# A change to a kernel

A Trainium2 kernel in Tile. Each change is traced through the code before it is run; then its result is given, and at the end why.

## The inputs

From the reference program:

~~~python
D_MODEL = 1024
BATCH = 1
SEQ = 512
DEPTH = 1
PLE_DIM = 256
CONV_CH = 512
CONV_WIDTH = 31
ATTN_HEADS = 4
ATTN_HD = 64
ATTN_VD = 2 * ATTN_HD
ATTN_QK = ATTN_HEADS * 2 * ATTN_HD
ATTN_W = ATTN_HEADS * ATTN_VD
POOL_CH = 512
POOL_WINDOWS = (2, 4, 8, 16)
POOL_GROUPS = 4
POOL_GC = POOL_CH // POOL_GROUPS
N_BRANCH = 3
D_FF = 4 * D_MODEL
REL_BUCKETS = 32
REL_MAX_DIST = 128
Q_BLOCK = 128
EPS = 1e-6
IN_SPLITS = (CONV_CH, CONV_CH, ATTN_QK, ATTN_QK, ATTN_W, POOL_CH, N_BRANCH * D_MODEL)
D_IN = CONV_CH * 2 + ATTN_QK * 2 + ATTN_W + POOL_CH + N_BRANCH * D_MODEL
kernel_name = "hybrid_gated_conv_diffattn_pool_block"
_drawn_inputs = setup_inputs
def setup_inputs(seed: int = 0) -> dict:
    key = jax.random.key(seed)
    ks = jax.random.split(key, 32)
    f32 = jnp.float32
    def nrm(k, shape, fan_in):
        return jax.random.normal(k, shape, f32) * (fan_in ** -0.5)
    def gain(k, shape):
        return 1.0 + 0.05 * jax.random.normal(k, shape, f32)
    def small(k, shape):
        return 0.02 * jax.random.normal(k, shape, f32)
    L = DEPTH
    return {
        "x": jax.random.normal(ks[0], (BATCH, SEQ, D_MODEL), f32),
        "p": jax.random.normal(ks[1], (DEPTH, BATCH, SEQ, PLE_DIM), f32),
        "rel_bias": 0.5 * jax.random.normal(ks[2], (REL_BUCKETS, ATTN_HEADS), f32),
        "g_pre_mix": gain(ks[3], (L, D_MODEL)),
        "w_in": nrm(ks[4], (L, D_MODEL, D_IN), D_MODEL),
        "conv_dw_w": nrm(ks[5], (L, CONV_WIDTH, 1, CONV_CH), CONV_WIDTH),
        "conv_dw_b": small(ks[6], (L, CONV_CH)),
        "conv_ln_g": gain(ks[7], (L, CONV_CH)),
        "conv_ln_b": small(ks[8], (L, CONV_CH)),
        "w_conv_out": nrm(ks[9], (L, CONV_CH, D_MODEL), CONV_CH),
        "lam_p": 0.1 * jax.random.normal(ks[10], (L, 4, ATTN_HD), f32),
        "subln_g": gain(ks[11], (L, ATTN_VD)),
        "w_attn_out": nrm(ks[12], (L, ATTN_W, D_MODEL), ATTN_W),
        "pool_w": nrm(ks[13], (L, POOL_GROUPS, POOL_GC, POOL_GC), POOL_GC),
        "pool_scale": gain(ks[14], (L, POOL_CH)),
        "w_pool_out": nrm(ks[15], (L, POOL_CH, D_MODEL), POOL_CH),
        "w_out": nrm(ks[16], (L, D_MODEL, D_MODEL), D_MODEL),
        "g_post_mix": gain(ks[17], (L, D_MODEL)),
        "g_pre_mlp": gain(ks[18], (L, D_MODEL)),
        "w_mlp_in": nrm(ks[19], (L, D_MODEL, D_FF), D_MODEL),
        "w_mlp_out": nrm(ks[20], (L, D_FF, D_MODEL), D_FF),
        "g_post_mlp": gain(ks[21], (L, D_MODEL)),
        "w_ple_proj": nrm(ks[22], (L, PLE_DIM, D_MODEL), PLE_DIM),
        "w_ple_gate": nrm(ks[23], (L, D_MODEL, D_MODEL), D_MODEL),
    }
def setup_inputs(seed=0):
    import zlib
    import numpy as np
    out = dict(_drawn_inputs(seed))
    spreads = {}
    factors = {'conv_dw_b': 3.995, 'conv_ln_g': 2.897, 'conv_ln_b': 8.0}
    for name, (base, spread) in spreads.items():
        noise = np.random.default_rng([zlib.crc32(name.encode()), seed]).standard_normal(out[name].shape)
        drawn = base * np.exp(spread * noise) if base else spread * noise
        out[name] = __import__('jax').numpy.asarray(drawn.astype(out[name].dtype))
    for name, factor in factors.items():
        out[name] = (out[name] * factor).astype(out[name].dtype)
    return out
~~~

## The kernel

This version passes the check below. Lines that stand in the diff are not repeated here, as marked.

~~~python
import math
from contextlib import ExitStack
import concourse.bass as bass
import concourse.tile as tile
from concourse import mybir
from concourse.masks import make_identity
from concourse._compat import with_exitstack
F32 = mybir.dt.float32
F32R = mybir.dt.float32r
AF = mybir.ActivationFunctionType
ALU = mybir.AluOpType
P = 128
S = 512
HALF = 256
D = 1024
KT = 8
DFF = 4096
NH = 4
CW = 31
WINDOWS = (2, 4, 8, 16)
# ... lines 21 to 27 stand in the diff
LN_G, LN_B, POOL_S = DW_B + 4, DW_B + 8, DW_B + 12
SUBLN = DW_B + 16
LAM = SUBLN + 1
CINV = LAM + 256
NPAR = CINV + 64
# ... lines 33 to 60 stand in the diff
    nc = tc.nc
    cp = ctx.enter_context(tc.tile_pool(name="cp", bufs=1))
    rawp = ctx.enter_context(tc.tile_pool(name="rawp", bufs=2))
# ... lines 64 to 73 stand in the diff
        uid[0] += 1
        return (pool or ap).tile([P, n], dt, tag=tag, name=f"{name}_{uid[0]}")
    def bank(tag="mm"):
        uid[0] += 1
        return ps.tile([P, S], F32, tag=tag, name=f"{tag}_{uid[0]}")
    def small(n, name):
        uid[0] += 1
        return sp.tile([P, n], F32, tag=f"{name}{n}", name=f"{name}_{uid[0]}", bufs=8)
    def mul_split(h, l, src, scale=1.0):
        nc.scalar.activation(out=h, in_=src, func=AF.Copy, scale=scale)
        nc.vector.scalar_tensor_tensor(out=l, in0=src, scalar=scale, in1=h.bitcast(F32),
                                       op0=ALU.mult, op1=ALU.subtract)
    def mm3(o, sh, sl, mh, ml, first, last):
        nc.tensor.matmul(out=o, lhsT=sh, rhs=mh, start=first, stop=False)
# ... lines 88 to 103 stand in the diff
    nc.sync.dma_start(out=oh_sb, in_=onehot)
    ident = cp.tile([P, P], F32, name="ident")
    make_identity(nc, ident)
    ones_col = cp.tile([P, 1], F32, name="ones_col")
    nc.vector.memset(ones_col, 1.0)
    mean_mat = cp.tile([P, P], F32, name="mean_mat")
    nc.vector.memset(mean_mat, 1.0 / S)
    neghalf = cp.tile([P, 4], F32, name="neghalf")
    nc.vector.memset(neghalf, -0.5)
    def pcol(c, n=1):
        return par_sb[:, c:c + n]
    def rstd_from(ssq, inv_n, n, name):
        c = small(n, name + "c")
        nc.vector.tensor_scalar(out=c, in0=ssq, scalar1=inv_n, scalar2=EPS, op0=ALU.mult, op1=ALU.add)
        r = small(n, name + "r")
        nc.gpsimd.tensor_tensor(out=r, in0=c, in1=neghalf[:, 0:n], op=ALU.pow)
        return r
    def rstd_pe(sq, lo, n, inv_n, rB, tag="at"):
        with tc.high_priority(offset=400):
            rstd_pe_(sq, lo, n, inv_n, rB, tag)
    def rstd_pe_(sq, lo, n, inv_n, rB, tag):
        b = bank(tag)
        for j in range(n):
            nc.tensor.matmul(out=b[:, j:j + 1], lhsT=sq[:, lo + j * P:lo + (j + 1) * P], rhs=ones_col,
                             start=True, stop=True)
        r = rstd_from(b[:, 0:n], inv_n, n, "pe")
        b2 = bank(tag)
        for j in range(n):
            nc.tensor.matmul(out=b2[:, j * P:(j + 1) * P], lhsT=r[:, j:j + 1].to_broadcast([P, P]),
                             rhs=ident, start=True, stop=True)
        nc.scalar.copy(out=rB[:, lo:lo + n * P], in_=b2[:, 0:n * P])
    scratch = {}
    def rstd_dma(sq, inv_n, name, tag="at"):
        with tc.high_priority(offset=400):
            return rstd_dma_(sq, inv_n, name, tag)
    def rstd_dma_(sq, inv_n, name, tag):
        b = bank(tag)
        nc.tensor.matmul(out=b[0:1, :], lhsT=ones_col, rhs=sq, start=True, stop=True)
        row = act_tile("row")[0:1, :]
        nc.scalar.copy(out=row, in_=b[0:1, :])
        d1 = dr.tile([1, S], F32, name=f"d1_{name}")
        d2 = dr.tile([P, 4], F32, name=f"d2_{name}")
        nc.gpsimd.dma_start(out=d1, in_=row)
        c4 = small(4, "c4")
        nc.gpsimd.dma_start(out=c4, in_=bass.AP(tensor=d1.tensor, offset=d1.offset, ap=[[4, P], [1, 4]]))
        r = rstd_from(c4, inv_n, 4, "dm")
        nc.gpsimd.dma_start(out=d2, in_=r)
        rB = act_tile("rB")
# ... lines 152 to 204 stand in the diff
        mul_split(h, l, x_t[kt], pcol(G_PRE_MIX + kt))
        xn.append((h, l))
    lam_t = cp.tile([P, 8], F32, name="lam_t")
    lam_s = cp.tile([P, 2, 64], F32, name="lam_s")
    for i in range(2):
        a0 = LAM + 128 * i
        nc.vector.tensor_tensor(out=lam_s[:, i, :], in0=pcol(a0, 64), in1=pcol(a0 + 64, 64), op=ALU.mult)
        nc.vector.reduce_sum(out=lam_t[:, i:i + 1], in_=lam_s[:, i, :], axis=mybir.AxisListType.X)
    nc.scalar.activation(out=lam_t[:, 2:4], in_=lam_t[:, 0:2], func=AF.Exp)
    nc.vector.tensor_tensor(out=lam_t[:, 4:5], in0=lam_t[:, 3:4], in1=lam_t[:, 2:3], op=ALU.subtract)
    nc.vector.tensor_scalar(out=lam_t[:, 5:6], in0=lam_t[:, 4:5], scalar1=-LAMBDA_INIT, scalar2=None, op0=ALU.add)
    neg_lam = lam_t[:, 5:6]
    sub_g = cp.tile([P, 1], F32, name="sub_g")
    nc.vector.tensor_scalar(out=sub_g, in0=pcol(SUBLN), scalar1=1.0 - LAMBDA_INIT, scalar2=None, op0=ALU.mult)
    rel_r = rawp.tile([NH, 640], F32, tag="raw", name="rel_r")
    nc.vector.memset(rel_r, NEG)
    b = bank("at")
    nc.tensor.matmul(out=b[0:NH, :], lhsT=rb_sb, rhs=oh_sb, start=True, stop=True)
    nc.scalar.copy(out=rel_r[:, 0:S], in_=b[0:NH, :])
    rel_d = dr.tile([NH, 640], F32, name="rel_d")
# ... lines 225 to 237 stand in the diff
        for b, sc in zip(bs, (ATT_SCALE, 1.0)):
            h, l = act_tile("qkh", F32R), act_tile("qkl", F32R)
            mul_split(h, l, b, sc)
            res.append((h, l))
        return res
    ATT_SCALE = 0.125
    v_hl = []
    o_hl = [None] * NH
    def load_bias(h):
        t = act_tile("bias")
        src = rep_d[h]
# ... lines 249 to 261 stand in the diff
            for ph in range(3):
                for m in range(2):
                    lhs = (qh, qh, ql)[ph][64 * m:64 * m + 64, qb * P:(qb + 1) * P]
# ... lines 265 to 283 stand in the diff
            nc.vector.tensor_tensor(out=c1, in0=rc[:, 1:2], in1=neg_lam, op=ALU.mult)
# ... lines 285 to 321 stand in the diff
    def evac_glu(bs):
        u = act_tile("u", n=S + CW - 1)
        nc.gpsimd.memset(u[:, 0:CW - 1], 0.0)
        sg = act_tile("sg")
        nc.scalar.activation(out=sg, in_=bs[1], func=AF.Sigmoid)
        nc.vector.tensor_tensor(out=u[:, CW - 1:], in0=bs[0], in1=sg, op=ALU.mult)
        return u
    def conv(ct, u):
        acc = act_tile("acc")
        w0 = DW_W + ct * CW
        nc.scalar.activation(out=acc, in_=u[:, 0:S], func=AF.Identity, scale=pcol(w0), bias=pcol(DW_B + ct))
        for k in range(1, CW):
            nc.vector.scalar_tensor_tensor(out=acc, in0=u[:, k:k + S], scalar=pcol(w0 + k), in1=acc,
                                           op0=ALU.mult, op1=ALU.add)
            yield 0.67
        c_acc[ct] = acc
    def conv_norm():
        def total(ts, name):
            t = act_tile(name)
            nc.vector.tensor_tensor(out=t, in0=ts[0], in1=ts[1], op=ALU.add)
            for z in ts[2:]:
                nc.vector.tensor_tensor(out=t, in0=t, in1=z, op=ALU.add)
            return t
        mu = bank("at")
        nc.tensor.matmul(out=mu, lhsT=mean_mat, rhs=total(c_acc, "csum"), start=True, stop=True)
        yield 1.8
        sqs = []
        for ct in range(4):
            nc.vector.tensor_tensor(out=c_acc[ct], in0=c_acc[ct], in1=mu, op=ALU.subtract)
            q = act_tile("csq")
            nc.scalar.activation(out=q, in_=c_acc[ct], func=AF.Square)
# ... lines 353 to 359 stand in the diff
            sg = act_tile("csg")
            nc.scalar.activation(out=sg, in_=a, func=AF.Sigmoid, scale=pcol(LN_G + ct), bias=pcol(LN_B + ct))
            nc.scalar.activation(out=a, in_=a, func=AF.Identity, scale=pcol(LN_G + ct), bias=pcol(LN_B + ct))
            nc.vector.tensor_tensor(out=a, in0=a, in1=sg, op=ALU.mult)
            hl = act_tile("ch", F32R), act_tile("cl", F32R)
            mul_split(*hl, a)
            c_hl[ct] = hl
            yield 1.9
    PADW = 16
    y_hl = [None] * 4
    pw_hl = []
    def evac_pool(bs):
        us = []
        for b in bs:
            u = act_tile("pu", n=PADW + S)
            nc.gpsimd.memset(u[:, 0:PADW], 0.0)
            nc.scalar.copy(out=u[:, PADW:], in_=b)
            us.append(u)
        return us
    def pool_group(g, u):
        w = WINDOWS[g]
        cur, step = u, 1
        while step < w:
            nxt = act_tile("win", n=PADW + S)
            lo = 2 * step - 1
            nc.vector.tensor_tensor(out=nxt[:, lo:], in0=cur[:, lo:], in1=cur[:, lo - step:PADW + S - step], op=ALU.add)
            cur, step = nxt, 2 * step
            yield 0.62
        d = act_tile("pd")
        nc.vector.scalar_tensor_tensor(out=d, in0=cur[:, PADW:], scalar=1.0 / w, in1=u[:, PADW:],
                                       op0=ALU.mult, op1=ALU.subtract)
        e = small(16, "pe")
        nc.vector.tensor_tensor(out=e[:, 0:w], in0=cur[:, PADW:PADW + w], in1=pcol(CINV + 16 * g, w), op=ALU.mult)
        nc.vector.tensor_tensor(out=d[:, 0:w], in0=e[:, 0:w], in1=u[:, PADW:PADW + w], op=ALU.subtract)
        h, l = act_tile("pdh", F32R), act_tile("pdl", F32R)
        mul_split(h, l, d)
        yield 1.6
        b = bank("at")
        wh, wl = pw_hl[0]
        mm3(b, wh[:, g * P:(g + 1) * P], wl[:, g * P:(g + 1) * P], h, l, True, True)
        hl = act_tile("yh", F32R), act_tile("yl", F32R)
# ... lines 401 to 448 stand in the diff
        return g
    ywt = [None]
    def y_mm(m, src):
        if m % 2 == 0:
            ywt[0] = next_chunk()
        wh, wl = ywt[0]
        b = bank()
        for kt in range(4):
            c0 = ((m % 2) * 4 + kt) * P
            mm3(b, wh[:, c0:c0 + P], wl[:, c0:c0 + P], *src[kt], kt == 0, kt == 3)
        return b
    def add_branch(m, g, b):
        with tc.high_priority(offset=300):
            if merged[m] is None:
                merged[m] = act_tile("merged")
                nc.vector.tensor_tensor(out=merged[m], in0=b, in1=g, op=ALU.mult)
            else:
# ... lines 466 to 494 stand in the diff
        hl = act_tile("mgh", F32R), act_tile("mgl", F32R)
        mul_split(*hl, merged[m])
        mg.append(hl)
    x_t = []
    for kt in range(KT):
        t = act_tile("x")
        nc.sync.dma_start(out=t, in_=xT[:, kt, :])
        x_t.append(t)
    HALVES = (slice(0, HALF), slice(HALF, S))
    def split_output(src, group, evac, done):
        cs = [next_chunk() for _ in range(4)]
        bs = [bank() for _ in range(4)]
        for kt in range(KT):
            for (wh, wl), b in zip(cs, bs):
                mm3(b, wh[:, kt * P:(kt + 1) * P], wl[:, kt * P:(kt + 1) * P], *src[kt], kt == 0, kt == KT - 1)
        for m in range(4):
            evac(m, bs[m], slice(0, S))
        cs = [next_chunk() for _ in range(4)]
        bs = [bank() for _ in range(4)]
        for hf in range(2):
            sl = HALVES[hf]
            for m in range(4):
                wh, wl = cs[m]
                for kt in range(KT):
                    mm3(bs[m][:, sl], wh[:, kt * P:(kt + 1) * P], wl[:, kt * P:(kt + 1) * P],
                        src[kt][0][:, sl], src[kt][1][:, sl], kt == 0, kt == KT - 1)
                evac(m + 4, bs[m], sl)
            done(hf)
    mix = [act_tile("mix") for _ in range(KT)]
    msum = act_tile("msum")
    def sum_squares(total, src, first, sl):
        if first:
            nc.scalar.activation(out=total[:, sl], in_=src, func=AF.Square)
        else:
            q = act_tile("sq")
            nc.scalar.activation(out=q[:, sl], in_=src, func=AF.Square)
            nc.vector.tensor_tensor(out=total[:, sl], in0=total[:, sl], in1=q[:, sl], op=ALU.add)
    def evac_mix(m, b, sl):
        sum_squares(msum, b[:, sl], m == 0, sl)
        nc.scalar.copy(out=mix[m][:, sl], in_=b[:, sl])
    xg = [(act_tile("xgh", F32R, "xn", xnp), act_tile("xgl", F32R, "xn", xnp)) for _ in range(KT)]
    mB = act_tile("mB")
    x1sum = act_tile("x1sum")
    def residual_half(hf, src, ssum, rB, gcol, xs):
        sl = HALVES[hf]
        rstd_pe(ssum, hf * HALF, 2, 1.0 / D, rB)
        for m in range(KT):
            nc.vector.scalar_tensor_tensor(out=src[m][:, sl], in0=src[m][:, sl], scalar=pcol(gcol + m),
                                           in1=rB[:, sl], op0=ALU.mult, op1=ALU.mult)
            nc.vector.tensor_tensor(out=xs[m][:, sl], in0=xs[m][:, sl], in1=src[m][:, sl], op=ALU.add)
            yield m, sl
    def mix_done(hf):
        for m, sl in residual_half(hf, mix, msum, mB, G_POST_MIX, x_t):
            mul_split(xg[m][0][:, sl], xg[m][1][:, sl], x_t[m][:, sl], pcol(G_PRE_MLP + m))
        for m in range(KT):
            sl = HALVES[hf]
            sum_squares(x1sum, x_t[m][:, sl], m == 0, sl)
    split_output(mg, None, evac_mix, mix_done)
    def side_by_side_halves(src):
        cs = [next_chunk() for _ in range(4)]
        bs = [bank() for _ in range(4)]
        for sl in HALVES:
            for kt in range(KT):
                for (wh, wl), b in zip(cs, bs):
                    mm3(b[:, sl], wh[:, kt * P:(kt + 1) * P], wl[:, kt * P:(kt + 1) * P],
                        src[kt][0][:, sl], src[kt][1][:, sl], kt == 0, kt == KT - 1)
        return bs
    def one_tile(src, tag="mm"):
        wh, wl = next_chunk()
        b = bank(tag)
        for kt in range(KT):
            mm3(b, wh[:, kt * P:(kt + 1) * P], wl[:, kt * P:(kt + 1) * P], *src[kt], kt == 0, kt == KT - 1)
        return b
    f = [act_tile("f") for _ in range(KT)]
    fsum = act_tile("fsum")
    fB = act_tile("fB")
    rB2 = [None]
    def hidden(b):
        t = act_tile("t")
        nc.vector.scalar_tensor_tensor(out=t, in0=b, scalar=0.0, in1=rB2[0], op0=ALU.max, op1=ALU.mult)
        nc.scalar.activation(out=t, in_=t, func=AF.Square)
        hl = act_tile("sh", F32R), act_tile("sl", F32R)
        mul_split(*hl, t)
        return hl
    x2 = []
    def evac_f(m, b, sl):
        nc.vector.tensor_tensor(out=f[m][:, sl], in0=f[m][:, sl], in1=b[:, sl], op=ALU.add)
        sum_squares(fsum, f[m][:, sl], m == 0, sl)
    def f_done(hf):
        if not x2:
            x2.extend((act_tile("x2h", F32R, "xn", xnp), act_tile("x2l", F32R, "xn", xnp)) for _ in range(KT))
        for m, sl in residual_half(hf, f, fsum, fB, G_POST_MLP, x_t):
            mul_split(x2[m][0][:, sl], x2[m][1][:, sl], x_t[m][:, sl])
    for quarter in range(4):
        s_hl = []
        if quarter == 0:
            bs = side_by_side_halves(xg)
            rB2[0] = rstd_dma(x1sum, 1.0 / D, "x1")
            s_hl = [hidden(b) for b in bs]
            s_hl += [hidden(one_tile(xg, "at" if i < 2 else "mm")) for i in range(4)]
        else:
            s_hl = [hidden(one_tile(xg)) for _ in range(8)]
        if quarter < 3:
            for m in range(KT):
                b = one_tile(s_hl)
                if quarter == 0:
                    nc.scalar.copy(out=f[m], in_=b)
                else:
                    nc.vector.tensor_tensor(out=f[m], in0=f[m], in1=b, op=ALU.add)
        else:
            split_output(s_hl, None, evac_f, f_done)
    proj = []
    for m in range(KT):
        t = act_tile("proj2")
        nc.sync.dma_start(out=t, in_=proj_d[m])
        proj.append(t)
    def finish(m, b, sl):
        g = act_tile("pg")
        nc.scalar.activation(out=g[:, sl], in_=b[:, sl], func=AF.Sigmoid)
        nc.vector.tensor_tensor(out=g[:, sl], in0=g[:, sl], in1=proj[m][:, sl], op=ALU.mult)
        nc.vector.tensor_tensor(out=g[:, sl], in0=g[:, sl], in1=x_t[m][:, sl], op=ALU.add)
        nc.sync.dma_start(out=out[:, m, sl], in_=g[:, sl])
    for m, b in enumerate(side_by_side_halves(x2)):
        finish(m, b, slice(0, S))
    for m in range(4, KT):
        b = one_tile(x2, "at")
        finish(m, b, slice(0, S))
def _rel_bucket(dist):
    import numpy as np
    f = np.float32
    n = np.maximum(dist, 0)
    nf = np.maximum(n, 1).astype(f)
    large = 16 + (np.log(nf / f(16)) / f(math.log(128 / 16)) * f(16)).astype(np.int32)
    return np.where(n < 16, n, np.minimum(large, 31))
def _layout(inp):
    import numpy as np
    g = {k: np.asarray(v) for k, v in inp.items()}
    f = np.float32
    def feat(a, n):
        return np.ascontiguousarray(a.T.reshape(n, P, S).transpose(1, 0, 2))
    def tiles(w):
        k, m = w.shape
        return w.reshape(k // P, P, m // P, P).transpose(2, 1, 0, 3)
    w_in = g["w_in"][0]
    cols = lambda a, n: w_in[:, a:a + n]
    m_tiles = lambda w: [t.reshape(P, -1) for t in tiles(w)]
    conv_a, conv_b = m_tiles(cols(0, 512)), m_tiles(cols(512, 512))
    q, k = m_tiles(cols(1024, 512)), m_tiles(cols(1536, 512))
    pool = m_tiles(cols(2560, 512))
    gates = m_tiles(cols(3072, 3072))
    v = cols(2048, 512).reshape(KT, P, 512).transpose(1, 0, 2)
    def pairs(w, n):
        t = tiles(w)
        return [t[i:i + n].transpose(1, 0, 2, 3).reshape(P, -1) for i in range(0, len(t), n)]
    ch = pairs(g["w_ple_proj"][0], 4)
    ch += [q[0], k[0]] + [v[:, 2 * i:2 * i + 2].reshape(P, -1) for i in range(4)]
    for i in range(4):
        ch += [conv_a[i], conv_b[i]]
        if i < 3:
            ch += [q[i + 1], k[i + 1]]
    ch += pool
    pw = np.zeros((P, 1024), f)
    pw[:, :512] = g["pool_w"][0].transpose(1, 0, 2).reshape(P, 512)
    ch += [pw]
    for br, w in ((2, "w_pool_out"), (1, "w_attn_out")):
        y = pairs(g[w][0], 2)
        for i in range(4):
            ch += gates[br * 8 + 2 * i:br * 8 + 2 * i + 2] + [y[i]]
    ch += gates[0:8] + pairs(g["w_conv_out"][0], 2)
    ch += m_tiles(g["w_out"][0])
    w1 = m_tiles(g["w_mlp_in"][0])
    for i in range(4):
        ch += w1[8 * i:8 * i + 8] + m_tiles(g["w_mlp_out"][0][1024 * i:1024 * i + 1024])
    ch += m_tiles(g["w_ple_gate"][0])
    if len(ch) % 2:
        ch.append(np.zeros((P, 1024), f))
    wts = np.ascontiguousarray(np.stack(ch).reshape(-1, 2, P, 1024).transpose(0, 2, 1, 3).reshape(-1, P, 2048))
    par = np.zeros((P, NPAR), f)
    vec = lambda a: a.reshape(-1, P).T
    for c, n in ((G_PRE_MIX, "g_pre_mix"), (G_POST_MIX, "g_post_mix"), (G_PRE_MLP, "g_pre_mlp"),
                 (G_POST_MLP, "g_post_mlp")):
        par[:, c:c + 8] = vec(g[n][0])
    dw = g["conv_dw_w"][0][:, 0, :]
    par[:, DW_W:DW_W + 4 * CW] = dw.reshape(CW, 4, P).transpose(2, 1, 0).reshape(P, -1)
    for c, n in ((DW_B, "conv_dw_b"), (LN_G, "conv_ln_g"), (LN_B, "conv_ln_b"), (POOL_S, "pool_scale")):
        par[:, c:c + 4] = vec(g[n][0])
    par[:, SUBLN] = g["subln_g"][0]
    par[:, LAM:LAM + 256] = g["lam_p"][0].reshape(1, 256)
    for i, w in enumerate(WINDOWS):
        par[:, CINV + 16 * i:CINV + 16 * i + 16] = (f(1.0) / np.minimum(np.arange(16) + 1, w).astype(f))[None]
    onehot = np.zeros((32, S), f)
    onehot[_rel_bucket(S - 1 - np.arange(S)), np.arange(S)] = 1.0
    return [feat(g["x"][0], KT), feat(g["p"][0, 0], 2), wts, par, np.ascontiguousarray(g["rel_bias"]), onehot]
_INS = ["xT", "pT", "wts", "par", "rel_bias", "onehot"]
_OUTS = [((P, KT, S), "float32")]
def kernel(**inputs):
    import numpy as _np
    import concourse.bacc as _bacc
    import concourse.tile as _tile
    from concourse import mybir as _mybir
    from concourse.bass_utils import run_bass_kernel_spmd as _run
    nc = _bacc.Bacc("TRN2", target_bir_lowering=False, num_devices=1)
    arrays, args = {}, []
    for name, a in zip(_INS, _layout(inputs)):
        arrays[f"in_{name}_dram"] = a
        args.append(nc.dram_tensor(f"in_{name}_dram", a.shape, _mybir.dt.from_np(a.dtype), kind="ExternalInput").ap())
    for i, (shape, dtype) in enumerate(_OUTS):
        dt = _mybir.dt.from_np(_np.dtype(dtype))
        args.append(nc.dram_tensor(f"out_{i}_dram", shape, dt, kind="ExternalOutput").ap())
    with _tile.TileContext(nc) as tc:
        block_kernel(tc, *args)
    r = _run(nc, [arrays], core_ids=[0])
    got = r.results[0]["out_0_dram"]
    return _np.ascontiguousarray(got.transpose(2, 1, 0).reshape(1, S, D))
~~~

## The check

Each version is built for the chip and then run in the instruction-level simulator with its race detector on. The run must end, and the outputs must be finite and agree with the reference within bounds. A version can fail by a data race, a semaphore race, a deadlock, NaN or inf, wrong values, a read of memory that it has not written, or a refusal by the build. The simulator fills memory that was never written with NaN and refuses most reads of bytes that still belong to an earlier tile. Tile gives a tile its slot at its first write; tiles of one tag take their slots in the order in which the code first writes them, while other ready work may be reordered; a deadlock over slots is found when the kernel is built.

## Change 1, to the kernel above

~~~diff
--- before.py
+++ after.py
@@ -21,7 +21,6 @@
 EPS = 1e-6
 NEG = -1e30
 LAMBDA_INIT = 0.8 - 0.6 * math.exp(-0.3 * 0)
-AHEAD = 4
 G_PRE_MIX, G_POST_MIX, G_PRE_MLP, G_POST_MLP = 0, 8, 16, 24
 DW_W = 32
 DW_B = DW_W + 4 * CW
@@ -33,28 +32,39 @@
 class Weights:
     def __init__(self, tc, wdram, raw_pool, hl_pool):
         self.tc, self.nc, self.w = tc, tc.nc, wdram
-        self.raw_pool, self.hl_pool = raw_pool, hl_pool
+        self.raw_pool = raw_pool
+        self.turns = [hl_pool] * 5
         self.n = wdram.shape[0] * 2
-        self.done = 0
-        self.tiles = {}
-        self.raw = None
+        self.loaded = self.done = 0
+        self.tiles, self.raw = {}, {}
+    def load(self, i):
+        while self.loaded <= min(i, self.n - 1):
+            c = self.loaded
+            if c % 2 == 0:
+                self.raw[c // 2] = self.raw_pool.tile([P, 2048], F32, tag="raw", name=f"raw{c}")
+            t = self.raw[c // 2]
+            if c < 2:
+                cols = slice(c * 1024, c * 1024 + 1024)
+                self.nc.sync.dma_start(out=t[:, cols], in_=self.w[0][:, cols])
+            elif c % 2 == 0:
+                self.nc.sync.dma_start(out=t, in_=self.w[c // 2])
+            self.loaded += 1
     def upto(self, i):
         nc = self.nc
         while self.done <= min(i, self.n - 1):
             c = self.done
+            pool = self.turns[c % len(self.turns)]
             with self.tc.high_priority(offset=1000):
-                if c % 2 == 0:
-                    self.raw = self.raw_pool.tile([P, 2048], F32, tag="raw", name=f"raw{c}")
-                    nc.sync.dma_start(out=self.raw, in_=self.w[c // 2])
-                src = self.raw[:, (c % 2) * 1024:(c % 2) * 1024 + 1024]
-                wh = self.hl_pool.tile([P, 1024], F32R, tag="wh", name=f"wh{c}")
-                wl = self.hl_pool.tile([P, 1024], F32R, tag="wl", name=f"wl{c}")
+                self.load(c)
+                src = self.raw[c // 2][:, (c % 2) * 1024:(c % 2) * 1024 + 1024]
+                wh = pool.tile([P, 1024], F32R, tag="wh", name=f"wh{c}")
+                wl = pool.tile([P, 1024], F32R, tag="wl", name=f"wl{c}")
                 nc.scalar.copy(out=wh, in_=src)
                 nc.vector.tensor_tensor(out=wl, in0=src, in1=wh.bitcast(F32), op=ALU.subtract)
             self.tiles[c] = (wh, wl)
             self.done += 1
     def get(self, i):
-        self.upto(i + AHEAD)
+        self.upto(i + len(self.turns) - 1)
         return self.tiles[i]
 @with_exitstack
 def block_kernel(ctx: ExitStack, tc: tile.TileContext, xT, pT, wts, par, rel_bias, onehot, out):
@@ -64,10 +74,11 @@
     hlp = ctx.enter_context(tc.tile_pool(name="hlp", bufs=5))
     xnp = ctx.enter_context(tc.tile_pool(name="xnp", bufs=16))
     ap = ctx.enter_context(tc.tile_pool(name="ap", bufs=42))
-    atp = ctx.enter_context(tc.tile_pool(name="atp", bufs=4))
     sp = ctx.enter_context(tc.tile_pool(name="sp", bufs=4))
+    atp_ctx = ExitStack()
     ps = ctx.enter_context(tc.tile_pool(name="ps", bufs=4, space=bass.MemoryType.PSUM))
     dr = ctx.enter_context(tc.tile_pool(name="dr", bufs=1, space=bass.MemoryType.DRAM))
+    atp = atp_ctx.enter_context(tc.tile_pool(name="atp", bufs=4))
     W = Weights(tc, wts, rawp, hlp)
     uid = [0]
     def act_tile(name, dt=F32, tag="a", pool=None, n=S):
@@ -88,16 +99,16 @@
         nc.tensor.matmul(out=o, lhsT=sh, rhs=ml, start=False, stop=False)
         nc.tensor.matmul(out=o, lhsT=sl, rhs=mh, start=False, stop=last)
     p_sb = [act_tile("p") for _ in range(2)]
-    for kt in range(2):
-        nc.sync.dma_start(out=p_sb[kt], in_=pT[:, kt, :])
-    W.upto(1)
+    nc.sync.dma_start(out=p_sb[0], in_=pT[:, 0, :])
+    W.load(0)
+    nc.sync.dma_start(out=p_sb[1], in_=pT[:, 1, :])
+    x_t = [act_tile("x") for _ in range(KT)]
     par_sb = cp.tile([P, NPAR], F32, name="par_sb")
+    for kt in range(KT):
+        nc.sync.dma_start(out=x_t[kt], in_=xT[:, kt, :])
+        if kt == 3:
+            W.load(1)
     nc.sync.dma_start(out=par_sb, in_=par)
-    x_t = []
-    for kt in range(KT):
-        t = act_tile("x")
-        nc.sync.dma_start(out=t, in_=xT[:, kt, :])
-        x_t.append(t)
     rb_sb = cp.tile([32, NH], F32, name="rb_sb")
     nc.sync.dma_start(out=rb_sb, in_=rel_bias)
     oh_sb = act_tile("oh_sb")[0:32, :]
@@ -152,53 +163,69 @@
         nc.gpsimd.dma_start(out=rB, in_=bass.AP(tensor=d2.tensor, offset=d2.offset, ap=[[0, P], [1, S]]))
         return rB
     streams = []
-    def pump(budget):
-        while budget > 0 and streams:
+    credit = [0.0]
+    def run(g):
+        try:
+            return next(g)
+        except StopIteration:
+            if g in streams:
+                streams.remove(g)
+            return None
+    def tick(us):
+        credit[0] += us
+        blocked = 0
+        while credit[0] > 0 and streams and blocked < len(streams):
             g = streams.pop(0)
-            try:
-                budget -= next(g)
-                streams.append(g)
-            except StopIteration:
-                pass
+            streams.append(g)
+            c = run(g)
+            if c is None:
+                blocked += 1
+            else:
+                blocked = 0
+                credit[0] -= c
+        credit[0] = min(credit[0], 0.0)
     def drain(*gens):
         for g in gens:
-            for _ in g:
-                pass
-            if g in streams:
-                streams.remove(g)
+            while g in streams:
+                c = run(g)
+                assert c is not None or g not in streams
     chunk = [0]
     def next_chunk():
         c = W.get(chunk[0])
         chunk[0] += 1
         return c
-    W.upto(2)
+    W.upto(0)
     p_hl = []
     for kt in range(2):
         h, l = act_tile("ph", F32R), act_tile("pl", F32R)
         mul_split(h, l, p_sb[kt])
         p_hl.append((h, l))
-    proj_d = dr.tile([KT, P, S], F32, name="proj_d")
-    for m in range(KT):
-        if m % 4 == 0:
-            wh, wl = next_chunk()
-        b = bank()
-        for kt in range(2):
-            c0 = ((m % 4) * 2 + kt) * P
-            mm3(b, wh[:, c0:c0 + P], wl[:, c0:c0 + P], *p_hl[kt], kt == 0, kt == 1)
-        t = act_tile("proj")
-        nc.scalar.copy(out=t, in_=b)
-        nc.sync.dma_start(out=proj_d[m], in_=t)
     ssum = act_tile("ssum")
-    for kt in range(KT):
+    def add_square(kt):
         if kt == 0:
             nc.scalar.activation(out=ssum, in_=x_t[0], func=AF.Square)
         else:
             q = act_tile("sq")
             nc.scalar.activation(out=q, in_=x_t[kt], func=AF.Square)
             nc.vector.tensor_tensor(out=ssum, in0=ssum, in1=q, op=ALU.add)
+    proj_d = dr.tile([KT, P, S], F32, name="proj_d")
+    for m in range(KT):
+        if m % 4 == 0:
+            W.upto(m // 4)
+            wh, wl = W.tiles[m // 4]
+            chunk[0] += 1
+        b = bank()
+        for kt in range(2):
+            c0 = ((m % 4) * 2 + kt) * P
+            mm3(b, wh[:, c0:c0 + P], wl[:, c0:c0 + P], *p_hl[kt], kt == 0, kt == 1)
+        add_square(m)
+        t = act_tile("proj")
+        nc.vector.tensor_copy(out=t, in_=b)
+        nc.gpsimd.dma_start(out=proj_d[m], in_=t)
     rB = act_tile("rB")
     rstd_pe(ssum, 0, 4, 1.0 / D, rB)
     xn = []
+    W.upto(3)
     for kt in range(KT):
         h, l = act_tile("xnh", F32R, "xn", xnp), act_tile("xnl", F32R, "xn", xnp)
         nc.vector.tensor_tensor(out=x_t[kt], in0=x_t[kt], in1=rB, op=ALU.mult)
@@ -225,13 +252,14 @@
     nc.sync.dma_start(out=rel_d, in_=rel_r)
     rep_d = dr.tile([NH, P, 640], F32, name="rep_d")
     nc.sync.dma_start(out=rep_d, in_=bass.AP(tensor=rel_d.tensor, offset=rel_d.offset, ap=[[640, NH], [0, P], [1, 640]]))
-    def project(n, evac):
+    def project(n, evac, rate=0.6):
         cs = [next_chunk() for _ in range(n)]
         bs = [bank() for _ in range(n)]
         for kt in range(KT):
             for (wh, wl), b in zip(cs, bs):
                 mm3(b, wh[:, kt * P:(kt + 1) * P], wl[:, kt * P:(kt + 1) * P], *xn[kt], kt == 0, kt == KT - 1)
-        with tc.high_priority(offset=300):
+            tick(0.65 * n * rate)
+        with tc.high_priority(offset=100):
             return evac(bs)
     def evac_qk(bs):
         res = []
@@ -249,13 +277,12 @@
         nc.sync.dma_start(out=t, in_=bass.AP(tensor=src.tensor, offset=src.offset + P - 1, ap=[[639, P], [1, S]]))
         return t
     biases = [load_bias(0)]
-    def attention(h, qk):
-        (qh, ql), (kh, kl) = qk
-        bias = biases[h]
-        if h + 1 < NH:
-            biases.append(load_bias(h + 1))
-        ob = None
-        for qb in range(4):
+    qk = []
+    def attention():
+        state = {}
+        def logits(i):
+            h, qb = divmod(i, 4)
+            (qh, ql), (kh, kl) = qk[h]
             n = (qb + 1) * P
             nn = max(n, HALF)
             lg = [bank("at") for _ in range(2)]
@@ -265,19 +292,20 @@
                     rhs = (kh, kl, kh)[ph][64 * m:64 * m + 64, 0:nn]
                     nc.tensor.matmul(out=lg[m][:, 0:nn], lhsT=lhs, rhs=rhs, start=ph == 0, stop=ph == 2)
             mx, sm = small(2, "mx"), small(2, "sm")
-            e = []
+            e = [act_tile("lg") for _ in range(2)]
             for m in range(2):
-                t = act_tile("lg")
-                nc.vector.tensor_tensor_reduce(out=t[:, 0:n], in0=lg[m][:, 0:n], in1=bias[:, S - n:S],
+                nc.vector.tensor_tensor_reduce(out=e[m][:, 0:n], in0=lg[m][:, 0:n], in1=biases[h][:, S - n:S],
                                                op0=ALU.add, op1=ALU.max, scale=1.0, scalar=-3.0e38,
                                                accum_out=mx[:, m:m + 1])
-                e.append(t)
             nm = small(2, "nm")
             nc.vector.tensor_scalar(out=nm, in0=mx, scalar1=-1.0, scalar2=None, op0=ALU.mult)
             for m in range(2):
                 nc.scalar.activation(out=e[m][:, 0:n], in_=e[m][:, 0:n], func=AF.Exp, bias=nm[:, m:m + 1],
                                      accum_out=sm[:, m:m + 1])
-            yield 2.2 * n / S + 0.2
+            state[i] = (e, sm)
+        def combine(i):
+            n = (i % 4 + 1) * P
+            e, sm = state[i]
             rc = small(2, "rc")
             nc.vector.reciprocal(out=rc, in_=sm)
             c1 = small(1, "c1")
@@ -285,37 +313,72 @@
             nc.scalar.activation(out=e[0][:, 0:n], in_=e[0][:, 0:n], func=AF.Copy, scale=rc[:, 0:1])
             nc.vector.scalar_tensor_tensor(out=e[0][:, 0:n], in0=e[1][:, 0:n], scalar=c1, in1=e[0][:, 0:n],
                                            op0=ALU.mult, op1=ALU.add)
+        def transpose(i):
+            qb = i % 4
+            e = state.pop(i)[0][0]
             tp = bank("at")
             for j in range(qb + 1):
-                nc.tensor.transpose(out=tp[:, j * P:(j + 1) * P], in_=e[0][:, j * P:(j + 1) * P], identity=ident)
-            nk = qb + 1 + (qb % 2 == 0)
+                nc.tensor.transpose(out=tp[:, j * P:(j + 1) * P], in_=e[:, j * P:(j + 1) * P], identity=ident)
             if qb % 2 == 0:
                 uid[0] += 1
-                at = [atp.tile([P, 4, HALF], F32R, tag="at", name=f"at{i}_{uid[0]}") for i in range(2)]
-                for t in at:
-                    nc.gpsimd.memset(t[:, nk - 1, 0:P].bitcast(F32), 0.0)
+                state["at"] = [atp.tile([P, 4, HALF], F32R, tag="at", name=f"at{z}_{uid[0]}") for z in range(2)]
+                for t in state["at"]:
+                    nc.gpsimd.memset(t[:, qb + 1, 0:P].bitcast(F32), 0.0)
             c0 = (qb % 2) * P
-            dst = [t[:, 0:qb + 1, c0:c0 + P] for t in at]
-            mul_split(dst[0], dst[1], tp[:, 0:n].rearrange("p (j q) -> p j q", q=P))
-            yield 0.8 * n / S + 0.7 * n / S + 0.2
-            if qb % 2 == 0:
-                continue
-            if ob is None:
-                ob = bank("at")
+            dst = [t[:, 0:qb + 1, c0:c0 + P] for t in state["at"]]
+            mul_split(dst[0], dst[1], tp[:, 0:(qb + 1) * P].rearrange("p (j q) -> p j q", q=P))
+        def values(i):
+            h, qb = divmod(i, 4)
+            if qb == 1:
+                state["ob"] = bank("at")
+            ob, at = state["ob"], state["at"]
             q0 = (qb - 1) * P
-            for j in range(nk):
+            for j in range(qb + 1):
                 vh, vl = (t[:, h * P:(h + 1) * P] for t in v_hl[j])
-                mm3(ob[:, q0:q0 + HALF], vh, vl, at[0][:, j, :], at[1][:, j, :], j == 0, j == nk - 1)
-        sq, o = act_tile("osq"), act_tile("o")
-        nc.scalar.activation(out=sq, in_=ob, func=AF.Square)
-        nc.scalar.copy(out=o, in_=ob)
-        yield 0.1
-        rB = rstd_dma(sq, 1.0 / P, f"sub{h}")
-        yield 0.1
-        nc.vector.scalar_tensor_tensor(out=o, in0=o, scalar=sub_g, in1=rB, op0=ALU.mult, op1=ALU.mult)
-        hl = act_tile("oh", F32R), act_tile("ol", F32R)
-        mul_split(*hl, o)
-        o_hl[h] = hl
+                mm3(ob[:, q0:q0 + HALF], vh, vl, at[0][:, j, :], at[1][:, j, :], j == 0, j == qb)
+            if qb == 3:
+                sq, o = act_tile("osq"), act_tile("o")
+                nc.scalar.activation(out=sq, in_=ob, func=AF.Square)
+                nc.scalar.copy(out=o, in_=ob)
+                state["o"] = (sq, o)
+        def normalize(h):
+            sq, o = state["o"]
+            rB = rstd_dma(sq, 1.0 / P, f"sub{h}")
+            state["fin", h] = (o, rB)
+        def finish(h):
+            o, rB = state.pop(("fin", h))
+            nc.vector.scalar_tensor_tensor(out=o, in0=o, scalar=sub_g, in1=rB, op0=ALU.mult, op1=ALU.mult)
+            hl = act_tile("oh", F32R), act_tile("ol", F32R)
+            mul_split(*hl, o)
+            o_hl[h] = hl
+        n = 4 * NH
+        for i in range(n + 3):
+            h, qb = divmod(i, 4)
+            if i < n:
+                while len(qk) <= h:
+                    yield None
+                if qb == 0 and h + 1 < NH:
+                    biases.append(load_bias(h + 1))
+                logits(i)
+                yield 2.5 * (qb + 1) / 4 + 0.2
+            if 0 < i <= n:
+                combine(i - 1)
+                yield 0.66 * ((i - 1) % 4 + 1) / 4 + 0.2
+            if 1 < i <= n + 1:
+                transpose(i - 2)
+                yield 0.66 * ((i - 2) % 4 + 1) / 4 + 0.1
+            if 2 < i <= n + 2 and (i - 3) % 2 == 1:
+                values(i - 3)
+                yield 0.3
+                if (i - 3) % 4 == 3:
+                    normalize((i - 3) // 4)
+                    yield 0.3
+            if i % 4 == 1 and i >= 9:
+                finish((i - 9) // 4)
+                yield 1.4
+        for z in range(6):
+            yield 1.0
+        finish(NH - 1)
         yield 1.4
     c_acc = [None] * 4
     c_hl = [None] * 4
@@ -353,7 +416,8 @@
             sqs.append(q)
         yield 2.5
         rB = rstd_dma(total(sqs, "csq2"), 1.0 / S, "ln")
-        yield 1.8
+        for z in range(12):
+            yield 1.0
         for ct in range(4):
             a = c_acc[ct]
             nc.vector.tensor_tensor(out=a, in0=a, in1=rB, op=ALU.mult)
@@ -401,48 +465,43 @@
         mul_split(*hl, b, pcol(POOL_S + g))
         y_hl[g] = hl
         yield 0.7
-    qk0 = project(2, evac_qk)
-    cs = [next_chunk() for _ in range(4)]
-    bs = [bank() for _ in range(4)]
-    for kt in range(KT):
-        wh, wl = cs[kt // 2]
-        c0 = (kt % 2) * S
-        for tb in range(4):
-            sh, sl = (t[:, tb * P:(tb + 1) * P] for t in xn[kt])
-            mm3(bs[tb], sh, sl, wh[:, c0:c0 + S], wl[:, c0:c0 + S], kt == 0, kt == KT - 1)
-    with tc.high_priority(offset=300):
-        for b in bs:
-            hl = act_tile("vh", F32R), act_tile("vl", F32R)
-            mul_split(*hl, b)
-            v_hl.append(hl)
-    att = [attention(0, qk0)]
+    def project_v():
+        cs = [next_chunk() for _ in range(4)]
+        bs = [bank() for _ in range(4)]
+        for kt in range(KT):
+            wh, wl = cs[kt // 2]
+            c0 = (kt % 2) * S
+            for tb in range(4):
+                sh, sl = (t[:, tb * P:(tb + 1) * P] for t in xn[kt])
+                mm3(bs[tb], sh, sl, wh[:, c0:c0 + S], wl[:, c0:c0 + S], kt == 0, kt == KT - 1)
+            tick(0.65 * 4 * 0.6)
+        with tc.high_priority(offset=100):
+            for b in bs:
+                hl = act_tile("vh", F32R), act_tile("vl", F32R)
+                mul_split(*hl, b)
+                v_hl.append(hl)
     conv_g = []
-    streams.append(att[0])
-    STEP = 3.4
     for i in range(4):
         u = project(2, evac_glu)
         conv_g.append(conv(i, u))
         streams.append(conv_g[i])
-        pump(2 * STEP)
-        if i < 3:
-            qk = project(2, evac_qk)
-            drain(att[i])
-            att.append(attention(i + 1, qk))
-            streams.insert(0, att[i + 1])
-            pump(2 * STEP)
+        qk_i = project(2, evac_qk)
+        if i == 0:
+            project_v()
+            att_g = attention()
+            streams.append(att_g)
+        qk.append(qk_i)
     pus = project(4, evac_pool)
-    pw = next_chunk()
-    pw_hl.append(pw)
+    pw_hl.append(next_chunk())
     pools = [pool_group(g, u) for g, u in enumerate(pus)]
-    for g in pools:
-        streams.insert(0, g)
-    pump(4 * STEP)
+    streams.extend(pools)
     merged = [None] * KT
     def gate_mm():
         wh, wl = next_chunk()
         b = bank()
         for kt in range(KT):
             mm3(b, wh[:, kt * P:(kt + 1) * P], wl[:, kt * P:(kt + 1) * P], *xn[kt], kt == 0, kt == KT - 1)
+            tick(0.65 * 0.5)
         g = act_tile("gate")
         with tc.high_priority(offset=300):
             nc.scalar.activation(out=g, in_=b, func=AF.Sigmoid)
@@ -466,29 +525,28 @@
                 nc.vector.tensor_tensor(out=g, in0=b, in1=g, op=ALU.mult)
                 nc.vector.tensor_tensor(out=merged[m], in0=merged[m], in1=g, op=ALU.add)
     for br in range(2):
-        if br == 0:
-            drain(*pools)
-            src = y_hl
-        else:
-            drain(*att)
-            src = o_hl
         for m in range(0, KT, 2):
             gs = [gate_mm(), gate_mm()]
+            if m == 0:
+                drain(*(pools if br == 0 else [att_g]))
             for i in range(2):
-                add_branch(m + i, gs[i], y_mm(m + i, src))
-            pump(3 * STEP - 2.5)
+                add_branch(m + i, gs[i], y_mm(m + i, y_hl if br == 0 else o_hl))
+                tick(1.0)
     gs = []
     norm_g = None
     for m in range(KT):
-        gs.append(gate_mm())
-        pump(STEP)
-        if not streams and norm_g is None:
+        if norm_g is None and not any(g in streams for g in conv_g):
             norm_g = conv_norm()
             streams.append(norm_g)
+        gs.append(gate_mm())
     drain(*conv_g)
     if norm_g is None:
         norm_g = conv_norm()
+        streams.append(norm_g)
     drain(norm_g)
+    atp_ctx.close()
+    hlp2 = ctx.enter_context(tc.tile_pool(name="hlp2", bufs=2))
+    W.turns = [hlp] * 5 + [hlp2] * 2
     mg = []
     for m in range(KT):
         add_branch(m, gs[m], y_mm(m, c_hl))
~~~

### Trace

1. Hunks in order.
- Weights: `AHEAD` goes. `turns = [hl_pool] * 5`, a separate `load`, and a dict `raw` appear. Tags touched are raw, wh and wl.
- Pools: `atp` (bufs=4) moves to its own `ExitStack`, opened last.
- Start: p, weight and x loads are reordered.
- Streams: `tick` with `credit` replaces `pump`, and `drain` changes.
- Projection: squares are interleaved, the proj copy moves to VectorE, and its store moves to the gpsimd queue.
- `project` ticks inside its kt loop.
- Attention becomes one generator over 16 blocks with `logits`, `combine`, `transpose`, `values`, `normalize` and `finish`, sharing `state`. It uses the "at" banks, atp tag "at" and ap tiles.
- `conv_norm` waits with 12 yields.
- The driver loop, branches and drains are rearranged.
- After the conv norm, `atp_ctx.close()`, `hlp2` (bufs=2) and `turns` of 7.

2. Weights. First trips: `W.load(0)` makes raw0 and loads columns 0:1024 of `w[0]`, and `W.load(1)` loads 1024:2048 into the same tile. `upto(0)` makes chunk 0 from the first half. At m=4, `W.upto(1)` makes chunk 1 from the second half, already loaded. `W.upto(3)` loads `w[1]` at c=2, and c=3 finds its half in `raw[1]`. Both new `slice` loads cover the tile exactly. `chunk[0]` is 2 after the loop, so the following `next_chunk()` calls start at 2, the old count. Does the layout order still match? `ch` holds q0, k0, v before conv_a0, conv_b0 in the `_layout` that is printed, and the diff shows no `_layout` hunk. The next step takes this up.

3. Chunk order against use. `_layout` gives, after the two ple projections: q0, k0, v×4, conv_a0, conv_b0, q1, k1, and so on. The new driver calls `u = project(2, evac_glu)` first at i=0, which takes chunks 2 and 3. Those are q0 and k0 in the printed `_layout`. Then `project(2, evac_qk)` takes chunks 4 and 5, which are v parts 0 and 1, and `project_v()` takes 6 to 9: v parts 2 and 3, conv_a0, conv_b0. From i=1 on, `evac_glu` takes chunks 10 and 11, which are q1 and k1. `evac_qk` takes 12 and 13: conv_a1 and conv_b1. The diff has no hunk after `add_branch(m, gs[m], y_mm(m, c_hl))`, so `_layout` stays as printed. The new order of consumption is conv, qk, v, conv, qk and so on, while the data order is qk, v, conv, qk. All shapes are [P, 1024], so nothing refuses. The values are wrong on every schedule: finite but different weights. This is one certain fault, of kind wrong values.

4. Later chunks. Total through i=3: new 8 conv + 8 qk + 4 v = 20; layout 6 + 8 + 6 = 20. So pool chunks line up again at 22, and everything behind them agrees. The fault of step 3 is confined to q, k, v and conv.

5. Attention's pipeline order. In trip i the code runs `logits(i)`, `combine(i - 1)`, `transpose(i - 2)`, then `values(i - 3)` when `(i - 3) % 2 == 1`. Does `values` see the tiles that belong to its block?
- i=2: `transpose(0)`, qb=0, creates pair A in `state["at"]`. It memsets `[:, 1, 0:P]` and writes `[:, 0:1, 0:128]`.
- i=3: `transpose(1)`, qb=1, writes `[:, 0:2, 128:256]` of pair A. `values(0)` is skipped.
- i=4: `transpose(2)`, qb=2, meets `if qb % 2 == 0` and rebinds `state["at"]` to pair B. It memsets `[:, 3, 0:128]` and writes `[:, 0:3, 0:128]`. Then `values(1)` runs `ob, at = state["ob"], state["at"]` and gets pair B, not A.
- `values(1)` has `range(2)`, and its rhs is `at[0][:, j, :]`, that is columns 0:256 for j=0 and 1.

6. Who writes pair B's columns 128:256 before that read? Only `transpose(3)`, in trip i=5, after `values(1)` in code order. Tile's dependencies follow code order, so the matmul is not made to wait for a later write. Pair B takes slots 2 and 3 of the four atp slots, since pair A took 0 and 1. Even if an early release let it reuse A's slots, the bytes would still belong to the earlier tile. So `mm3(ob[:, q0:q0 + HALF], ...)` reads 512 bytes per partition per j of never-written memory. No line closes this, and it is met at the first `values` call.

7. Middle and last trips. At i=6, `transpose(4)` (head 1, qb=0) makes pair C, with only `[:, 0:1, 0:128]` and `[:, 1, 0:128]` written. `values(3)` then reads j=0..3 over all 256 columns. Most of that is another tile's data. At i=18, `transpose(16)` is barred by `i <= n + 1`, so `values(15)` alone gets the right pair.

8. Other attention state. `state.pop(i)[0][0]` takes e[0] after `combine`. `normalize((i - 3) // 4)` follows qb=3 directly. `finish` runs at i=9, 13 and 17 for heads 0, 1 and 2, after `normalize` at 6, 10 and 14. Head 3 is finished after the loop. These agree.

9. PSUM "at": `ob` holds one bank from i=4 to i=6, logits hold two and `tp` one, which makes four. The others are short-lived, and `mu` comes after attention is drained. TensorE writes only PSUM here, and the proj copy on VectorE reads PSUM, which the engine may do. The gpsimd DMA reads SBUF tile `t`, also legal.

10. ap's 42 slots. Around `evac_pool`, live tiles are roughly 8 to 12 for qk, 8 for v, 2 biases, 7 for conv, about 6 logits, a few o tiles and 4 `pu`. That comes near 42. The stream positions depend on credit and cannot be fixed exactly here, so a slot deadlock at build is possible but not shown.

11. Second pool. `atp` is 4 × 4096 = 16384 bytes per partition, and `hlp2` is 2 tags × 2 × 4096 = 16384, so the space swaps evenly. atp was opened last and is closed first, after `att_g` was drained. With 7 turns, four consecutive chunks fit in 5 + 2 slots.

12. Weighing. Two faults are certain: wrong weight chunks (step 3), which only show in the final comparison, and the read of atp columns not yet written (steps 5 to 7), which stops the simulator at the first `values`. The latter is met first. A slot deadlock stays as a lesser possibility. The forecast is a read of memory never written.

Verdict before the run: it reads memory that it has not written, or goes out of bounds (chance of passing: 2 in 100).

### Result

The version read memory that it had not written, or went out of bounds.

~~~text
RuntimeError: Attempt to read data for sbuf tensor at0_148_971 (id: 176) accessed memory that's partially uninitialized
~~~

## Trying a fix

Steps 5 and 6 found this: `at0_148_971` is a pair that `transpose(2)` bound to `state["at"]` before `values(1)` read it. A repair can key pairs by block, keeping the pipeline. Step 3's chunk order also needs `_layout` to follow the new driver.

~~~diff
--- before.py
+++ after.py
@@ -322,9 +322,9 @@
             if qb % 2 == 0:
                 uid[0] += 1
-                state["at"] = [atp.tile([P, 4, HALF], F32R, tag="at", name=f"at{z}_{uid[0]}") for z in range(2)]
-                for t in state["at"]:
+                state["at", i // 2] = [atp.tile([P, 4, HALF], F32R, tag="at", name=f"at{z}_{uid[0]}") for z in range(2)]
+                for t in state["at", i // 2]:
                     nc.gpsimd.memset(t[:, qb + 1, 0:P].bitcast(F32), 0.0)
             c0 = (qb % 2) * P
-            dst = [t[:, 0:qb + 1, c0:c0 + P] for t in state["at"]]
+            dst = [t[:, 0:qb + 1, c0:c0 + P] for t in state["at", i // 2]]
             mul_split(dst[0], dst[1], tp[:, 0:(qb + 1) * P].rearrange("p (j q) -> p j q", q=P))
         def values(i):
@@ -332,5 +332,5 @@
             if qb == 1:
                 state["ob"] = bank("at")
-            ob, at = state["ob"], state["at"]
+            ob, at = state["ob"], state.pop(("at", i // 2))
             q0 = (qb - 1) * P
             for j in range(qb + 1):
@@ -706,9 +706,8 @@
         return [t[i:i + n].transpose(1, 0, 2, 3).reshape(P, -1) for i in range(0, len(t), n)]
     ch = pairs(g["w_ple_proj"][0], 4)
-    ch += [q[0], k[0]] + [v[:, 2 * i:2 * i + 2].reshape(P, -1) for i in range(4)]
     for i in range(4):
-        ch += [conv_a[i], conv_b[i]]
-        if i < 3:
-            ch += [q[i + 1], k[i + 1]]
+        ch += [conv_a[i], conv_b[i], q[i], k[i]]
+        if i == 0:
+            ch += [v[:, 2 * j:2 * j + 2].reshape(P, -1) for j in range(4)]
     ch += pool
     pw = np.zeros((P, 1024), f)
~~~

Blocks 0 and 1 share key 0, blocks 2 and 3 key 1, so each `values` reads columns that both transposes wrote. At most two pairs live at once, which fits the four `atp` slots. The chunk list still has 20 entries before the pool chunks, now in driver order. No tile is added. The build passed with the same stream schedule, so a slot deadlock is unlikely; wrong values from another slip remain the lesser risk. Chance of passing: 84 in 100.

The patched version passed the check.

The run confirms the three hunks together (two for the keys, one for `_layout`), in the simulator, not on a chip; the `_layout` hunk was never tested alone. The patch cures both faults, adds no order and gives up nothing. The named `at0` tile is one tile of a pair, not a pair; that it belongs to the second pair is likely, as the message gives no trip. "20 entries before the pool chunks" leaves out the two projection chunks: 22 stand before them. Columns 0:128 of each last `j` come from the memset.

## Why change 1 failed

The rule comes from the code and the message: a read takes the tile bound when the read is issued, and Tile does not make it wait for a write that stands later in the code. In the earlier kernel the transpose, the split and the `mm3` calls of one `qb` pair ran in sequence, with no later transpose between. A chip would multiply `v` by the wrong block's weights and by stale bytes, giving wrong attention output (not run).

The trace in hindsight. The forecast was right, by the real cause. Steps 5 and 6 decided it and hold, and so do the 512 bytes (128 columns of 4 bytes) and the trips in step 7. Step 7's "Most of that is another tile's data" is false: of the eight 128-column blocks that `values(3)` reads, two hold what `transpose(4)` wrote and six were not written in pair C. If pair C took the slots of pair A, four of those six were never written by any `atp` tile.

Step 3's second fault, the chunk order, is real in the printed `_layout`. The patched version does not have it, because its layout emits conv, q, k and then v. The failing run stopped before any comparison, so the wrong values were never seen. Step 10 rested on a guess at slot occupancy. The build went through, and the patched version passed, which settles that doubt about a slot deadlock.

To carry over. When a loop is turned into a software pipeline that keeps tiles under one shared name, be it a variable or a dictionary key, walk the first trips and check that each consumer takes its tile before a later stage rebinds the name, or give each group of blocks its own key. When the order of weight use changes, check the host layout too.
